# A change to a kernel

A Trainium2 kernel in raw Bass. Each change is traced through the code before it is run; then its result is given, and at the end why.

## The inputs

From the reference program:

~~~python
D_MODEL = 2048
BATCH = 1
SEQ = 256
DEPTH = 1
HEAD_DIM = 128
N_HEADS = D_MODEL // HEAD_DIM
MIX_W = N_HEADS * HEAD_DIM
A_HEADS = 3 * N_HEADS // 8
C_HEADS = N_HEADS // 4
B_HEADS = N_HEADS - A_HEADS - C_HEADS
A_W = A_HEADS * HEAD_DIM
B_W = B_HEADS * HEAD_DIM
C_W = C_HEADS * HEAD_DIM
DIL_PATTERNS = ((128, 1), (512, 4), (2048, 16))
BAND_BLK = 128
NSA_KV = 2
NSA_GROUP = B_HEADS // NSA_KV
KV_W = NSA_KV * HEAD_DIM
CMP_LEN = 32
CMP_STRIDE = 16
SLC_LEN = 64
SLC_TOPN = 8
NSA_WINDOW = 512
FORCE = 1e4
MOBA_BLK = 256
MOBA_TOPK = 3
GATHER_QBLK = 16
REL_BUCKETS = 32
REL_MAX_DIST = 1024
PEER_HEADS = 8
PEER_NKEYS = 128
PEER_EXPERTS = PEER_NKEYS * PEER_NKEYS
PEER_DQ = 256
PEER_TOPK = 16
PEER_TOKBLK = 128
PLE_DIM = 256
EPS = 1e-6
PROJ_SPLITS = (A_W, A_W, A_W, B_W, KV_W, KV_W, KV_W, KV_W, KV_W, KV_W, 3 * B_HEADS, C_W, C_W, C_W)
PROJ_COLS = sum(PROJ_SPLITS)
PROJ_BOUNDS = tuple(int(c) for c in np.cumsum(PROJ_SPLITS)[:-1])
_drawn_inputs = setup_inputs
def setup_inputs(seed: int = 0) -> dict:
    key = jax.random.key(seed)
    k = jax.random.split(key, 20)
    f32 = jnp.float32
    def nrm(kk, shape, scale):
        return jax.random.normal(kk, shape, f32) * scale
    return {
        'x': nrm(k[0], (BATCH, SEQ, D_MODEL), 1.0),
        'p': nrm(k[1], (DEPTH, BATCH, SEQ, PLE_DIM), 1.0),
        'ln_mix': 1.0 + nrm(k[2], (DEPTH, D_MODEL), 0.02),
        'w_in': nrm(k[3], (DEPTH, D_MODEL, PROJ_COLS), D_MODEL ** -0.5),
        'cmp_wk': nrm(k[4], (DEPTH, CMP_LEN, HEAD_DIM, HEAD_DIM), (CMP_LEN * HEAD_DIM) ** -0.5),
        'cmp_wv': nrm(k[5], (DEPTH, CMP_LEN, HEAD_DIM, HEAD_DIM), (CMP_LEN * HEAD_DIM) ** -0.5),
        'cmp_pos': nrm(k[6], (DEPTH, CMP_LEN, HEAD_DIM), 0.1),
        'out_norm': 1.0 + nrm(k[7], (DEPTH, MIX_W), 0.02),
        'w_out': nrm(k[8], (DEPTH, MIX_W, D_MODEL), MIX_W ** -0.5),
        'rel_bias': nrm(k[9], (REL_BUCKETS, N_HEADS), 0.5),
        'ln_ffn': 1.0 + nrm(k[10], (DEPTH, D_MODEL), 0.02),
        'peer_wq': nrm(k[11], (DEPTH, D_MODEL, PEER_HEADS * PEER_DQ), D_MODEL ** -0.5),
        'peer_keys': nrm(k[12], (DEPTH, PEER_HEADS, 2, PEER_NKEYS, PEER_DQ // 2), (PEER_DQ // 2) ** -0.5),
        'peer_u': nrm(k[13], (DEPTH, PEER_EXPERTS, D_MODEL), D_MODEL ** -0.5),
        'peer_v': nrm(k[14], (DEPTH, PEER_EXPERTS, D_MODEL), PEER_HEADS ** -0.5),
        'ln_ple': 1.0 + nrm(k[15], (DEPTH, D_MODEL), 0.02),
        'ple_gate': nrm(k[16], (DEPTH, D_MODEL, D_MODEL), D_MODEL ** -0.5),
        'ple_proj': nrm(k[17], (DEPTH, PLE_DIM, D_MODEL), PLE_DIM ** -0.5),
        'ln_final': 1.0 + nrm(k[18], (D_MODEL,), 0.02),
    }
def setup_inputs(seed=0):
    import zlib
    import numpy as np
    out = dict(_drawn_inputs(seed))
    spreads = {}
    factors = {'out_norm': 2.83, 'ln_ffn': 8.617, 'ln_ple': 64.0, 'ln_final': 8.126}
    for name, (base, spread) in spreads.items():
        noise = np.random.default_rng([zlib.crc32(name.encode()), seed]).standard_normal(out[name].shape)
        drawn = base * np.exp(spread * noise) if base else spread * noise
        out[name] = __import__('jax').numpy.asarray(drawn.astype(out[name].dtype))
    for name, factor in factors.items():
        out[name] = (out[name] * factor).astype(out[name].dtype)
    return out
~~~

## The kernel

This version passes the check below. Parts that the changes do not touch are left out, as marked.

~~~python
import math
import numpy as np
import concourse.bass as bass
from concourse import mybir
SEQ, D, HD = 256, 2048, 128
P = 128
TT = SEQ // P
KT = D // P
A_H, B_H, C_H, KV = 6, 6, 4, 2
NH = A_H + B_H + C_H
GROUP = B_H // KV
GATES = 3 * B_H
CMP_LEN, CMP_STRIDE = 32, 16
NCMP = (SEQ - CMP_LEN) // CMP_STRIDE + 1
NCMP0 = (P - CMP_LEN) // CMP_STRIDE + 1
PEER_H, NKEYS, TOPK = 8, 128, 16
# ... lines 17 to 31 left out
IN_ORDER = [KC // 2, VC // 2, *range(QB // 2, KC // 2), KS // 2, VS // 2, KW // 2, VW // 2,
            *[(u + 2 * n) // 2 for n in range(A_H // 2) for u in (QA, KA, VA)],
            QC // 2, KCC // 2, QC // 2 + 1, KCC // 2 + 1, VCC // 2, VCC // 2 + 1]
AT_GROUP = {g: n for n, g in enumerate(IN_ORDER)}
Q_UNIT = [*range(QA, QA + A_H), *range(QB, QB + B_H), *range(QC, QC + C_H)]
SQ_UNIT = [*range(KA, KA + A_H), *range(KS, KS + B_H), *range(KCC, KCC + C_H)]
CHUNK_K, CHUNK_C = 8, 256
WQ_K, WQ_RING = 4, 8
RING = 4
GRING = 8
# ... lines 42 to 49 stand in the diff
VBODY = 8
TOKB = 4
RLEN = 384
def bias_table():
# ... lines 54 to 63 left out
    count = (dist <= 128).astype(int) + (dist % 4 == 0) + (dist % 16 == 0)
    dilated = np.where((dist >= 0) & (count > 0), np.log(np.maximum(count, 1)), NEG)
# ... lines 66 to 68 left out
def calls():
    out = []
    for h in range(B_H):
        g = h // GROUP
        out.append((QB + h, KS + g, VS + g, A_H + h, A_H + h, "full", 3 * h + 1, True, False))
        out.append((QB + h, KW + g, VW + g, A_H + h, A_H + h, "full", 3 * h + 2, False, False))
        out.append((QB + h, g, g, A_H + h, A_H + h, "cmp", 3 * h, False, True))
    for h in range(A_H):
        out.append((QA + h, KA + h, VA + h, h, h, "full", None, True, True))
# ... lines 78 to 82 left out
        self.eng, self.sem, self.n, self.base = eng, sem, 0, 0
# ... lines 84 to 92 left out
        self.before, self.per_turn = self.n, per_turn
# ... lines 94 to 97 left out
def build(nc, x, p, ln_mix, w_in, cmp_wk, cmp_wv, cmp_pos, out_norm, w_out, rel_bias, ln_ffn, peer_wq,
          peer_keys, peer_u, peer_v, ln_ple, ple_gate, ple_proj, ln_final, table, out):
    fp32, f32r, i32, u32 = mybir.dt.float32, mybir.dt.float32r, mybir.dt.int32, mybir.dt.uint32
# ... lines 101 to 103 left out
    def at(name, offset, shape, dt=fp32):
        return nc.alloc_sbuf_tensor_at(name, shape, dt, offset=base + offset)
    def placer(start):
        cursor = [start]
        def place(name, shape, dt=fp32):
            o = cursor[0]
            cursor[0] += -(-int(np.prod(shape[1:])) * size[dt] // 32) * 32
            return at(name, o, shape, dt)
        return place, cursor
    KB = 1024
    hres = at("hres", 0, [P, TT, D])
# ... lines 115 to 122 left out
    pr = at("pr", 136 * KB, [P, UNITS, SEQ])
# ... lines 124 to 126 left out
    gatest = at("gatest", o_att + 3072, [GATES, SEQ])
# ... lines 128 to 130 left out
    orms = at("orms", 184 * KB, [P, 3, SEQ])
    wqraw = [at(f"wqraw{r}", (40 + 4 * r) * KB, [P, WQ_K, CHUNK_C]) for r in range(6)] + \
        [at(f"wqraw{r}", (152 + 4 * (r - 6)) * KB, [P, WQ_K, CHUNK_C]) for r in range(6, WQ_RING)]
    xf = at("xf", 136 * KB, [P, KT, SEQ])
    fsq = [at(f"fsq{b}", (168 + 2 * b) * KB, [P, TT, CHUNK_C]) for b in range(4)]
    qt = at("qt", 64 * KB, [P, 4, 2, SEQ])
    keyst = at("keyst", 190 * KB, [P, 2 * PEER_H, NKEYS])
    scores = at("scores", 168 * KB, [P, TT * PEER_H, 2, NKEYS])
# ... lines 139 to 142 left out
    ptt = at("ptt", 34 * KB, [P, PLE // P, SEQ])
    spread = at("spread", 32 * KB, [P, TT, NKEYS, P])
# ... lines 145 to 147 left out
    o_spread = [190 * KB, 160 * KB]
    tsl = [at("tsl0", 198 * KB, [P, 3, P]), at("tsl1", 201 * KB, [P, 3, P])]
    hot1 = [[at(f"hot1_{t}_{b}", o_spread[t] + 2 * b * KB, [P, TOKB, NKEYS]) for b in range(HOTS[t])]
# ... lines 151 to 162 stand in the diff
    place, cursor = placer(172 * KB)
    wg = place("wg", [P, KT, GATES])
    wghi = place("wghi", [P, KT, GATES], f32r)
# ... lines 166 to 168 left out
    assert cursor[0] <= 184 * KB
    place, cursor = placer(188 * KB)
# ... lines 171 to 176 left out
    assert cursor[0] <= 200 * KB, cursor[0]
    place, cursor = placer(184 * KB)
    s1 = place("s1", [P, 2, NKEYS])
    s2 = place("s2", [P, 2, NKEYS])
    cand = place("cand", [P, TOPK, TOPK])
    cand2 = place("cand2", [P, TOPK, TOPK])
    pick = place("pick", [P, 2, TOPK, TOPK])
    assert cursor[0] <= 190 * KB
    place, cursor = placer(200 * KB)
    ident = place("ident", [P, P])
    ones = place("ones", [P, P])
    posn = at("posn", 200 * KB + 1024, [CMP_LEN, HD])
    ongn = at("ongn", 200 * KB + 1536, [NH, HD])
    gainn = at("gainn", 200 * KB + 2048, [2 * KT, HD])
    vrow.append(at("vrow_last", cursor[0], [P, VGATH]))
# ... lines 192 to 197 stand in the diff
    ongt = place("ongt", [P, NH])
    valid = place("valid", [P, 1])
    ssq = place("ssq", [P, TT])
    rstd = place("rstd", [P, TT])
# ... lines 202 to 212 stand in the diff
    iota = place("iota", [P, NKEYS])
    expert = [place(f"expert{b}", [P, TOPK], i32) for b in range(2)]
    gsum = [place(f"gsum{b}", [P, 1]) for b in range(2)]
    gexp = [place(f"gexp{b}", [P, TOPK]) for b in range(2)]
    dots = [place(f"dots{b}", [P, TOPK]) for b in range(2)]
    gel = [place(f"gel{b}", [P, TOPK]) for b in range(2)]
# ... lines 219 to 221 left out
    vidx = [place(f"vidx{r}", [P, TT, VBODY // 2], i32) for r in range(2)]
    assert base + cursor[0] <= nc.sbuf_usable_end, (base + cursor[0], nc.sbuf_usable_end)
    SPREAD_BANK = [6, 7, 0, 1]
    banks = nc.alloc_psum_tensor("banks", [P, 8, 512], fp32)
    bank = [banks[:, b, :] for b in range(8)]
    X_BANKS = [(4, 8), (0, 4)]
    v_blocks = [slice(max((b + 1) * VCOL - VGATH, 0), (b + 2) * VCOL - VGATH) for b in range(VBLK)]
# ... lines 229 to 231 left out
    def sem(name):
        return nc.alloc_semaphore(name)
# ... lines 234 to 253 left out
    TURNS_BEFORE = {s: sum(NG[t] // 2 for t in stages[:n]) for n, s in enumerate(stages)}
# ... lines 255 to 272 left out
    hot_ready, hot1_ready = sem("tile0_one_hots"), sem("tile1_even_first_one_hots")
    hot2_ready, idx4_ready = sem("tile1_one_hots"), sem("indices_of_four_tokens")
    spread_mm, spread_sb = [[sem(f"{n}{t}") for t in range(TT)] for n in ("spread_products", "spread_copied")]
# ... lines 276 to 281 stand in the diff
    pt2_mm, pt2_sb, pp_mm, pp_sb = sem("p_transposed"), sem("p_copied"), sem("pp_mm"), sem("pp_sb")
    ple_added, out_sem = sem("ple_added"), sem("out_written")
# ... lines 284 to 289 stand in the diff
    CMP_PARTS = 4
    CALL_AT = {2 * AT_GROUP[VW // 2] + 2 + c: c for c in range(3 * B_H + A_H)}
    CALL_AT |= {2 * AT_GROUP[KCC // 2 + 1] + 1 + n: 3 * B_H + A_H + n for n in range(C_H)}
# ... lines 293 to 299 left out
    for c, call in enumerate(CALLS):
        if call[7]:
            HEAD_ORD[call[4]] = len(HEAD_ORD)
    LAST = {c: call[4] for c, call in enumerate(CALLS) if call[8]}
# ... lines 304 to 311 left out
    SPREADS = P // TOKB
    PER_STEP = SPREADS // PEER_H
    PICK_AT = 13
    V_TURNS = NKEYS // VBODY
# ... lines 316 to 318 left out
    with block:
        @block.sync
        def _(sp):
            for tt in range(TT):
                sp.dma_start(hres[:, tt, :], x[0, tt * P:(tt + 1) * P, :]).then_inc(x_in, 16)
            sp.dma_start(gain[:, :], ln_mix[0:1, :].partition_broadcast(P)).then_inc(gain_in, 16)
            def stream(stage, ngroups, after=None, between=None):
# ... lines 326 to 341 left out
                if stage == "gate":
                    sp.wait_ge(clo_ready, NKEYS)
# ... lines 344 to 349 left out
            for n in range(IN_CHUNKS):
                g, half, r = IN_ORDER[n // 2], n % 2, n % RING
# ... lines 352 to 364 left out
            def x_once_more():
                sp.wait_ge(s_pv, NC_)
                for tt in range(TT):
                    sp.dma_start(hres[:, tt, :], x[0, tt * P:(tt + 1) * P, :]).then_inc(x_in, 16)
# ... lines 369 to 389 left out
            sp.wait_ge(spread_sb[0], SPREADS)
            vview = peer_v[0].rearrange("(c q) d -> q c d", q=P)
            def v_load(c, r):
                sp.dma_start(vraw[r % VRING][:, :], vview[:, bass.ds(c, 1), VGATH:D]
                             .rearrange("q o d -> q (o d)")).then_inc(v_landed[r % VRING], 16)
            for c in range(VBODY):
                if c >= VRING:
                    sp.wait_ge(v_lo_mm, c - VRING + 1)
                v_load(c, c)
            with sp.Fori(1, V_TURNS) as i:
                for r in range(VBODY):
                    sp.wait_ge(v_lo_mm, VBODY * i + r - VRING + 1)
                    v_load(VBODY * i + r, r)
            sp.wait_ge(clo_ready, NKEYS - VRING)
            stream("gate", NG["gate"])
            sp.dma_start(gain[:, :], ln_final[None, :].partition_broadcast(P)).then_inc(gain_in, 16)
            for half in range(2):
                for tt in range(TT):
                    cols = slice(half * D // 2, (half + 1) * D // 2)
                    sp.wait_ge(fin_done[half], (tt + 1) * (half + 1))
                    sp.dma_start(out[0, tt * P:(tt + 1) * P, cols], xn[:, tt, cols]).then_inc(out_sem, 16)
            sp.wait_ge(out_sem, 16 * 2 * TT)
        @block.gpsimd
        def _(pool):
            pool.memset(ident[:, :], 0.0).then_inc(pool_step, 1)
# ... lines 415 to 437 left out
            for kv, unit in ((0, KC), (1, VC)):
                for g in range(KV):
                    a = pr[:, unit + g, :]
                    win = bass.AP(tensor=a.tensor, offset=a.offset, ap=[a.ap[0], [1, CMP_LEN], [CMP_STRIDE, NCMP]])
                    pool.tensor_tensor(xcmp[:, kv, :, g, :], win, post[:, :, None].broadcast_to([P, CMP_LEN, NCMP]),
                                       ALU.add).then_inc(xcmp_ready, 1)
# ... lines 444 to 454 left out
            def unpack(s):
                pool.wait_ge(chosen, 2 * (s + 1))
                pool.nop(nofuse=True)
                pool.tensor_copy(bidxf[:, :, :], bidx[:, :, :]).then_inc(unpacked, 1)
                pool.tensor_copy(topf[:, :, :], topi[:, :, :]).then_inc(unpacked, 1)
# ... lines 460 to 469 left out
            def name_experts(s, b):
# ... lines 471 to 481 left out
                pool.tensor_copy(expert[b][:, :], bidxf[:, 1, :]).then_inc(routed, 1)
# ... lines 483 to 488 left out
            def fetch(pairs, peeled, last=False):
                for b in range(2):
# ... lines 491 to 493 left out
                    for k in range(TOPK):
                        slot = k % GRING
                        if not (peeled and b == 0 and k < GRING):
                            pool.wait_ge(eaten, s * TOPK + k - GRING + 1)
                        pool.nop(nofuse=True)
                        dst = early_rows[slot] if peeled else rows[slot]
                        pool.indirect_dma_start(dst[:, :], None, peer_u[0],
                                                bass.IndirectOffsetOnAxis(ap=expert[b][:, k:k + 1], axis=0))\
# ... lines 502 to 515 left out
            with pool.Fori(1, PAIRS - 1) as i:
                ps.enter(i - 1, 2 * PICK_STEPS)
                fetch(i, False)
# ... lines 519 to 540 stand in the diff
                if not peeled:
                    pool.wait_ge(spread_mm[1], 4 * i + m - 3)
                if not (peeled and m == 0):
                    pool.wait_ge(hot1_ready, TOKB * n)
                pool.tensor_copy(idx4[:, :], tsl[1][:, 0, bass.ds((4 * i + m) * TOKB, TOKB)]).then_inc(idx4_ready, 1)
# ... lines 546 to 550 left out
            pool.wait_ge(tsl_sb[1], 1)
            for m in (0, 2):
                even_first_hots(0, m, True)
# ... lines 554 to 564 stand in the diff
            for g in range(NG["gate"] - 1):
                pool.wait_ge(ple_added, g + 1)
                cols = slice(g * CHUNK_C, (g + 1) * CHUNK_C)
                pool.tensor_tensor(xn[:, :, cols], hres[:, :, cols],
                                   gain[:, None, cols].broadcast_to([P, TT, CHUNK_C]), ALU.mult).then_inc(gained, 1)
        @block.scalar
        def _(act):
            def norm_sums(name):
                act.activation(xn[:, 0, :], hres[:, 0, :], ACT.Square, accum_out=ssq[:, 0:1]).then_inc(norm_sq[name], 1)
                act.wait_ge(norm_root[name], 1)
                act.activation(rstd[:, :], ssq[:, :], ACT.Sqrt).then_inc(norm_root[name], 1)
            def take_hi(name):
                for b in range(8):
                    tt, kb = b // 4, b % 4
                    act.wait_ge(tr_done[name], b + 1)
                    act.copy(xthi[:, 4 * kb:4 * kb + 4, tt * P:(tt + 1) * P],
                             bank[2 + b % 4][:, :].rearrange("p (a t) -> p a t", a=4)).then_inc(tr_hi[name], 1)
            def split_hi(stage, turn, r, peeled):
# ... lines 583 to 585 left out
                act.copy(whi[r % 2][:, :, :], raw[r][:, :, :]).then_inc(hi_ready[stage], 1)
# ... lines 587 to 615 left out
            def gate_weights_hi():
                act.wait_ge(wg_in, 16)
                act.copy(wghi[:, :, :], wg[:, :, :]).then_inc(gate_hi, 1)
# ... lines 619 to 638 left out
            def copy_pt(c):
# ... lines 640 to 643 left out
                act.copy(pts[c % 2][0:rows_, 0:w], bank[4][0:rows_, 0:w]).then_inc(s_pts, 1)
            def head_out(c):
                h = LAST[c]
                act.wait_ge(s_pv, c + 1)
                act.copy(pr[:, Q_UNIT[h], :], bank[6 + HEAD_ORD[h] % 2][:, 0:SEQ]).then_inc(s_ot, 1)
# ... lines 649 to 657 left out
            def y_high(n):
# ... lines 659 to 661 left out
                act.copy(xthi[:, a:b, :], heads(n, Q_UNIT)).then_inc(y_hi, 1)
            split_hi("in", 0, 1, True)
            gate_weights_hi()
            for j in range(IN_CHUNKS + 1):
# ... lines 666 to 672 left out
                if j == GATE_AT:
                    act.wait_ge(gate_mm, 1)
                    act.activation(gatest[:, :], bank[7][0:GATES, 0:SEQ], ACT.Sigmoid).then_inc(gate_sig, 1)
# ... lines 676 to 699 left out
            def row_squares(g):
# ... lines 701 to 703 left out
                cols = slice(g * CHUNK_C, (g + 1) * CHUNK_C)
# ... lines 705 to 725 left out
            def take_queries(g):
# ... lines 727 to 729 left out
                act.copy(qt[:, g % 4, :, :], bank[g % 2][:, :].rearrange("p (u t) -> p u t", u=2)).then_inc(evac["wq"], 1)
# ... lines 731 to 736 left out
            def route_exp(turn, b, peeled):
                s = 2 * turn + b
                act.wait_ge(chosen, 2 * (s + 1))
                act.mul(nbest[:, :], best[:, 0:1], -1.0).then_inc(nbest_ready, 1)
# ... lines 741 to 748 left out
            def copy_x(tt):
                act.copy(xps[tt][:, :], xn[:, tt, :]).then_inc(x_copied, 1)
# ... lines 751 to 754 left out
            def gelu(turn, b):
                act.wait_ge(eaten, (2 * turn + b + 1) * TOPK)
# ... lines 757 to 781 left out
            for k in range(PLE // P):
                act.wait_ge(pt2_mm, k + 1)
                act.copy(ptt[:, k, :], bank[2 + k][:, 0:SEQ]).then_inc(pt2_sb, 1)
            for n in range(8):
                act.wait_ge(pp_mm, n + 1)
                tt, cb = n // 4, n % 4
                act.copy(pp_made[:, tt, cb * 512:(cb + 1) * 512], bank[n % 2][:, :]).then_inc(pp_sb, 1)
# ... lines 789 to 792 left out
            def take_spread(tt, q, m):
                act.wait_ge(spread_mm[tt], q + 1)
                act.copy(spread[:, tt, :, bass.ds(TOKB * q, TOKB)].rearrange("p i t -> p t i"),
                         bank[SPREAD_BANK[m % HOTS[tt]]][:, :].rearrange("p (t i) -> p t i", t=TOKB)).then_inc(spread_sb[tt], 1)
            def tile0_hots(q, m, peeled):
# ... lines 798 to 800 left out
                for c in range(2):
                    for a in range(TOKB):
                        act.activation(h[c][:, a, :], iota[:, :], ACT.Abs, scale=-1.0,
                                       bias=tsl[0][:, c, bass.ds(TOKB * q + a, 1)]).then_inc(hot_dist, 1)
# ... lines 805 to 810 left out
                for a in range(TOKB):
                    act.activation(h[1][:, a, :], h[1][:, a, :], ACT.Copy,
                                   scale=tsl[0][:, 2, bass.ds(TOKB * q + a, 1)]).then_inc(hot_ready, 1)
            def peer(i, spreading, last, first=False):
                for b in range(2):
# ... lines 816 to 819 left out
                    if spreading:
                        q = (2 * (i - HALF) + b) * PER_STEP
                        for m in range(PER_STEP):
                            tile0_hots(q + m, m, first and b == 0)
# ... lines 824 to 827 left out
            with act.Fori(1, HALF) as i:
                peer(i, False, False)
            act.wait_ge(tsl_mm[0], 1)
            act.copy(tsl[0][:, :, :], bank[5][:, 0:3 * P].rearrange("p (a t) -> p a t", a=3)).then_inc(tsl_sb[0], 1)
            act.wait_ge(pp_out, 16)
            act.wait_ge(tsl_sb[0], 1)
            peer(HALF, True, False, first=True)
            with act.Fori(HALF + 1, PAIRS - 1) as i:
# ... lines 836 to 838 left out
            act.copy(tsl[1][:, :, :], bank[5][:, 0:3 * P].rearrange("p (a t) -> p a t", a=3)).then_inc(tsl_sb[1], 1)
            with act.Fori(0, SPREADS // 4) as i:
                for m in range(4):
                    take_spread(1, 4 * i + m, m)
            act.wait_ge(spread_sb[1], SPREADS)
            def v_halves(i, r, peeled=False):
                c = VBODY * i + r
                if not (peeled and r < 2):
                    act.wait_ge(v_lo_mm, c - 1)
                act.copy(chi[r % 2][:, :, :], spread[:, :, bass.ds(c, 1), :].rearrange("p a o t -> p a (o t)"))\
                    .then_inc(chi_ready, 1)
# ... lines 850 to 861 stand in the diff
            act.wait_ge(small_sb, 3)
            for n, blk in enumerate(T_BLOCKS):
                for j in range(2):
                    act.wait_ge(tr_done["ple"], 2 * n + j + 1)
                    for u in range(2):
                        k = 4 * blk + 2 * j + u
# ... lines 868 to 874 stand in the diff
            act.wait_ge(norm_root["ple"], 1)
            act.activation(rstd[:, :], ssq[:, :], ACT.Sqrt).then_inc(norm_root["ple"], 1)
            act.wait_ge(norm_done["ple"], 1)
            def group_squares(group):
                cols = bass.ds(group * CHUNK_C, CHUNK_C)
                for tt in range(TT):
                    act.activation(squares[:, tt, cols], hres[:, tt, cols], ACT.Square,
                                   accum_out=ssqs[:, tt, bass.ds(group, 1)]).then_inc(ple_sq, 1)
            def sigmoid_out(group, parity):
                act.wait_ge(mm_done["gate"], 2 * group + 2)
                first = isinstance(group, int) and group == 0
                if not first:
                    act.wait_ge(ple_added, group)
                for tt in range(TT):
                    cols = slice(tt * CHUNK_C, (tt + 1) * CHUNK_C)
                    act.activation(sig[parity][:, cols], bank[parity][:, cols], ACT.Sigmoid, scale=rstd[:, tt:tt + 1])\
                        .then_inc(evac["gate"], 1)
                if not first:
# ... lines 893 to 904 left out
        def _(dve):
# ... lines 906 to 916 left out
            def norm_piece(name, b):
                tt, cols = b // 4, slice(b % 4 * 512, (b % 4 + 1) * 512)
                dve.scalar_tensor_tensor(out=xn[:, tt, cols], in0=hres[:, tt, cols], scalar=rstd[:, tt:tt + 1],
                                         in1=gain[:, cols], op0=ALU.mult, op1=ALU.mult).then_inc(norm_done[name], 1)
            def take_lo(name, b):
                tt, kb = b // 4, b % 4
                dve.wait_ge(tr_hi[name], b + 1)
                dst = (slice(None), slice(4 * kb, 4 * kb + 4), slice(tt * P, (tt + 1) * P))
                dve.tensor_tensor(xtlo[dst], bank[2 + b % 4][:, :].rearrange("p (a t) -> p a t", a=4),
                                  xthi[dst].bitcast(fp32), ALU.subtract).then_inc(tr_lo[name], 1)
# ... lines 927 to 1057 left out
            def add_mixer(group, parity):
# ... lines 1059 to 1061 left out
                cols = bass.ds(group * CHUNK_C, CHUNK_C)
# ... lines 1063 to 1111 left out
            def split_pairs(s):
                st.wait()
                dve.tensor_scalar(bidx[:, 0, :], bestj[:, :], 4, None, ALU.logical_shift_right).then_inc(chosen, 1)
                dve.tensor_scalar(bidx[:, 1, :], bestj[:, :], TOPK - 1, None, ALU.bitwise_and).then_inc(chosen, 1)
            ROUTE_STEPS = 2 + 2 + 3 + 1 + 3 + 1
            def tile1_hots(i, m, peeled):
# ... lines 1118 to 1120 left out
                if m % 2:
                    dve.tensor_tensor(hot1[1][m][:, :, :], iota[:, None, :].broadcast_to([P, TOKB, NKEYS]),
                                      tsl[1][:, 0, bass.ds(TOKB * q, TOKB)][:, :, None]
                                      .broadcast_to([P, TOKB, NKEYS]), ALU.is_equal).then_inc(hot2_ready, 1)
                for a in range(TOKB):
                    t = TOKB * q + a
                    dve.tensor_scalar(hot2[1][m][:, a, :], iota[:, :], tsl[1][:, 1, bass.ds(t, 1)],
                                      tsl[1][:, 2, bass.ds(t, 1)], ALU.is_equal, ALU.mult).then_inc(hot2_ready, 1)
# ... lines 1129 to 1136 left out
            def peer_step(turn, b, tt, first=False, last=False, ring=rows):
                s = 2 * turn + b
                for k in range(TOPK):
                    dve.wait_ge(fetched[k % GRING], (s * (TOPK // GRING) + k // GRING + 1) * 16)
# ... lines 1141 to 1164 left out
            dve.tensor_scalar(ssq[:, :], ssq[:, :], 1.0 / D, EPS, ALU.mult, ALU.add).then_inc(norm_root["ffn"], 1)
# ... lines 1166 to 1199 left out
            with dve.Fori(1, SPREADS // 4) as i:
                for m in range(4):
                    tile1_hots(i, m, False)
            dve.wait_ge(spread_sb[1], SPREADS)
            def use_v_row(i, r, tt, peeled):
                n = TT * r + tt
                dve.wait_ge(fetched[n % VROWS], 16 * (U_FETCHES + TT * VBODY // VROWS * i + n // VROWS + 1))
                if not (peeled and r == 0):
                    dve.wait_ge(v_used, TT * VBODY * i + n - TT + 1)
                dve.scalar_tensor_tensor(out=hres[:, tt, 0:VGATH], in0=vrow[n % VROWS][:, :],
                                         scalar=slot_coef[:, bass.ds(VBODY * i + r + tt * SLOTS, 1)],
                                         in1=hres[:, tt, 0:VGATH], op0=ALU.mult, op1=ALU.add).then_inc(v_used, 1)
            def v_lows(i, r, peeled=False):
                c = VBODY * i + r
                dve.wait_ge(chi_ready, c + 1)
                if not (peeled and r < 2):
                    dve.wait_ge(v_hi_mm, c - 1)
                dve.tensor_tensor(clo[r % 2][:, :, :], spread[:, :, bass.ds(c, 1), :].rearrange("p a o t -> p a (o t)"),
# ... lines 1218 to 1224 stand in the diff
                v_lows(0, r, True)
# ... lines 1226 to 1236 stand in the diff
                    for u in range(2):
                        k = 4 * blk + 2 * j + u
                        dve.wait_ge(tr_hi["ple"], 4 * n + 2 * j + 2)
                        dve.scalar_tensor_tensor(out=xtlo[:, k, :], in0=bank[T_BANKS[n % 2][j]][:, u * SEQ:(u + 1) * SEQ],
                                                 scalar=gaint[:, 1, k:k + 1], in1=xthi[:, k, :].bitcast(fp32),
                                                 op0=ALU.mult, op1=ALU.subtract).then_inc(tr_lo["ple"], 1)
            def ple_root():
                dve.wait_ge(norm_sq["ple"], TT)
                dve.tensor_scalar(ssq[:, :], ssq[:, :], 1.0 / D, EPS, ALU.mult, ALU.add).then_inc(norm_root["ple"], 1)
                dve.wait_ge(norm_root["ple"], 2)
                dve.reciprocal(rstd[:, :], rstd[:, :]).then_inc(norm_done["ple"], 1)
            def add_ple(group, parity):
                dve.wait_ge(evac["gate"], TT * group + TT)
                cols = bass.ds(group * CHUNK_C, CHUNK_C)
                g = sig[parity][:, :].rearrange("p (t c) -> p t c", t=TT)
                st.did(dve.tensor_tensor(g, g, pp[:, :, cols], ALU.mult))
                st.wait()
                dve.tensor_tensor(hres[:, :, cols], hres[:, :, cols], g, ALU.add).then_inc(ple_added, 1)
# ... lines 1255 to 1281 left out
            dve.tensor_scalar(ssq[:, :], ssq[:, :], 1.0 / D, EPS, ALU.mult, ALU.add).then_inc(fin_root, 1)
# ... lines 1283 to 1293 left out
        def _(pe):
# ... lines 1295 to 1305 left out
            def chunk(stage, i, r, peeled):
# ... lines 1307 to 1312 left out
                for k in range(CHUNK_K):
                    kk = r % 2 * CHUNK_K + k
                    for u in range(2):
                        cols = slice(u * P, (u + 1) * P)
                        start = r % 2 == 0 and k == 0 and u == 0
                        stop = r % 2 == 1 and k == CHUNK_K - 1
                        hi, lo = whi[r % 2], wlo[r % 2]
                        dst = acc[:, u * SEQ:(u + 1) * SEQ]
                        parts = [(xthi[:, kk, cols], hi[:, k, :]), (xthi[:, kk, cols], lo[:, k, :]),
                                 (xtlo[:, kk, cols], hi[:, k, :])]
                        for n, (a, b) in enumerate(parts):
                            last = pe.matmul(dst, a, b, start=start and n == 0, stop=stop and n == 2,
                                             skip_group_check=True)
# ... lines 1326 to 1339 left out
            pe.transpose(bank[6][:, 0:CMP_LEN], posn[:, :], ident[0:CMP_LEN, 0:CMP_LEN]).then_inc(small_tr, 1)
            pe.transpose(bank[6][:, CMP_LEN:CMP_LEN + NH], ongn[:, :], ident[0:NH, 0:NH]).then_inc(small_tr, 1)
# ... lines 1342 to 1345 left out
            def in_chunk(j):
                n, half = j // 2, j % 2
                g, acc, hi, lo = IN_ORDER[n], bank[n % 2], whi[j % 2], wlo[j % 2]
# ... lines 1349 to 1351 left out
                for k in range(CHUNK_K):
                    kk = half * CHUNK_K + k
                    for u in range(2):
                        cols = slice(u * P, (u + 1) * P)
# ... lines 1356 to 1413 left out
            def score(c):
# ... lines 1415 to 1417 left out
                dst = bank[2 + c % 2]
# ... lines 1419 to 1430 left out
            def transpose_probs(c):
# ... lines 1432 to 1435 left out
                dst, pr_, dg = bank[4], pb[c % 3], diag[c % 2]
# ... lines 1437 to 1444 left out
            def values(c):
                _, _, v, _, h, kind, _, first, final = CALLS[c]
# ... lines 1447 to 1454 left out
                dst, pt = bank[6 + n % 2], pts[c % 2]
                if kind == "full":
                    pe.matmul(dst[:, 0:SEQ], pr[:, v, 0:P], pt[:, 0:SEQ], start=first, stop=False,
                              skip_group_check=True)
                    last = pe.matmul(dst[:, P:SEQ], pr[:, v, P:SEQ], pt[:, SEQ:RLEN], start=False, stop=final,
                                     skip_group_check=True)
                else:
                    pe.matmul(dst[:, 0:P], vcm[0:NCMP0, v, :], pt[0:NCMP0, 0:P], start=False, stop=False,
                              skip_group_check=True)
                    last = pe.matmul(dst[:, P:SEQ], vcm[0:NCMP, v, :], pt[0:NCMP, P:SEQ], start=False, stop=final,
                                     skip_group_check=True)
# ... lines 1466 to 1569 left out
            def transpose_slots(tt):
                pe.wait_ge(coef_ready, (tt + 1) * PEER_H)
                cols = slice(tt * SLOTS, (tt + 1) * SLOTS)
                for a, src in enumerate((slot_idx[:, 0, cols], slot_idx[:, 1, cols], slot_coef[:, cols])):
                    last = pe.transpose(bank[5][:, a * P:(a + 1) * P], src, ident[:, :])
                last.then_inc(tsl_mm[tt], 1)
            def spread_group(tt, i, m, peeled):
# ... lines 1577 to 1584 left out
                if not peeled:
                    pe.wait_ge(spread_sb[tt], q + 1 - HOTS[tt])
# ... lines 1587 to 1590 left out
            for tt in range(TT):
                transpose_slots(tt)
                for m in range(HOTS[tt]):
                    spread_group(tt, 0, m, True)
# ... lines 1595 to 1601 stand in the diff
                    if x is clo[r % 2]:
# ... lines 1603 to 1617 stand in the diff
            for r in range(VBODY):
                v_products(0, r, first=r == 0)
            with pe.Fori(1, V_TURNS - 1) as i:
                for r in range(VBODY):
                    v_products(i, r)
            for r in range(VBODY - 1):
                v_products(V_TURNS - 1, r)
            pe.wait_ge(vhi_ready, NKEYS)
# ... lines 1626 to 1643 stand in the diff
                    for u in range(2):
                        k = 4 * blk + 2 * j + u
                        for tt in range(TT):
# ... lines 1647 to 1653 stand in the diff
         "peer_wq", "peer_keys", "peer_u", "peer_v", "ln_ple", "ple_gate", "ple_proj", "ln_final"]
def kernel(**inputs):
    import concourse.bacc as bacc
# ... lines 1657 to 1659 left out
    for name in NAMES:
        a = np.ascontiguousarray(inputs[name])
        arrays[f"{name}_dram"] = a
        args.append(nc.dram_tensor(f"{name}_dram", a.shape, mybir.dt.from_np(a.dtype), kind="ExternalInput").ap())
    arrays["table_dram"] = bias_table()
    args.append(nc.dram_tensor("table_dram", arrays["table_dram"].shape, mybir.dt.float32, kind="ExternalInput").ap())
    args.append(nc.dram_tensor("out_dram", (1, SEQ, D), mybir.dt.float32, kind="ExternalOutput").ap())
# ... lines 1667 to 1669 left out
~~~

## The check

Each version is built for the chip and then run in the instruction-level simulator with its race detector on. The run must end, and the outputs must be finite and agree with the reference within bounds. A version can fail by a data race, a semaphore race, a deadlock, NaN or inf, wrong values, a read of memory that it has not written, or a refusal by the build. The simulator fills memory that was never written with NaN and refuses most reads of bytes that still belong to an earlier tile.

## Change 1, to the kernel above

~~~diff
--- before.py
+++ after.py
@@ -42,8 +42,10 @@
 SLOTS = PEER_H * TOPK
 VBLK = 3
 VCOL = 512
-VGATH = 576
+VGATH = 704
+VPLAIN = 128
 VDENSE = D - VGATH
+VSPLIT = VDENSE - VPLAIN
 PIECE = 64
 VRING = 4
 VROWS = 8
@@ -151,12 +153,16 @@
             for t in range(TT)]
     hot2 = [[at(f"hot2_{t}_{b}", o_spread[t] + 2 * (HOTS[t] + b) * KB, [P, TOKB, NKEYS]) for b in range(HOTS[t])]
             for t in range(TT)]
-    vraw = [at(f"vraw{r}", (176 + 6 * r) * KB, [P, VDENSE]) for r in range(VRING)]
-    vlo = [at(f"vlo{r}", (176 + 6 * r) * KB, [P, VDENSE], f32r) for r in range(VRING)]
-    vhi = [at(f"vhi{b}", (160 + 6 * b) * KB, [P, VDENSE], f32r) for b in range(2)]
-    chi = [at(f"chi{b}", (172 + b) * KB, [P, TT, P], f32r) for b in range(2)]
-    clo = [at(f"clo{b}", (174 + b) * KB, [P, TT, P], f32r) for b in range(2)]
-    vrow = [at(f"vrow{r}", 16 * KB + 4 * VGATH * r, [P, VGATH]) for r in range(VROWS - 1)]
+    vraw = [at(f"vraw{r}", (176 * KB + 256) + 4 * VDENSE * r, [P, VDENSE]) for r in range(VRING)]
+    vlo = [at(f"vlo{r}", (176 * KB + 256) + 4 * VDENSE * r + 4 * VPLAIN, [P, VSPLIT], f32r) for r in range(VRING)]
+    vhi = [at(f"vhi{b}", 160 * KB + 4 * VSPLIT * b, [P, VSPLIT], f32r) for b in range(2)]
+    chi = [at(f"chi{b}", (172 + b) * KB + 256, [P, TT, P], f32r) for b in range(2)]
+    clo = [at(f"clo{b}", (174 + b) * KB + 256, [P, TT, P], f32r) for b in range(2)]
+    vrow = [at(f"vrow{r}", 16 * KB + 4 * VGATH * r, [P, VGATH]) for r in range(5)]
+    vrow.append(at("vrow5", 160 * KB + 8 * VSPLIT, [P, VGATH]))
+    vrow.append(at("vrow6", 176 * KB + 256 + 4 * VRING * VDENSE, [P, VGATH]))
+    vplain = at("vplain", 16 * KB, [P, TT * P])
+    assert 8 * VSPLIT + 4 * VGATH + 16 * P * TT <= 16 * KB + 256 and 4 * VRING * VDENSE + 4 * VGATH <= 24 * KB - 256
     pp = at("pp", 136 * KB, [P, TT, D])
     squares = at("squares", 160 * KB, [P, TT, D])
     sig = [at(f"sig{b}", (152 + 2 * b) * KB, [P, TT * CHUNK_C]) for b in range(2)]
@@ -192,6 +198,11 @@
     slot_idx = place("slot_idx", [P, 2, TT * SLOTS])
     top = place("top", [P, 2, TOPK])
     topi = place("topi", [P, 2, TOPK], u32)
+    topf = place("topf", [P, 2, TOPK])
+    best = place("best", [P, TOPK])
+    bestj = place("bestj", [P, TOPK], u32)
+    bidx = place("bidx", [P, 2, TOPK], u32)
+    bidxf = place("bidxf", [P, 2, TOPK])
     slot_row = place("slot_row", [P, TT * SLOTS], i32)
     slot_coef = place("slot_coef", [P, TT * SLOTS])
     post = place("post", [P, CMP_LEN])
@@ -202,11 +213,6 @@
     negmax = [place(f"negmax{b}", [P, TT]) for b in range(2)]
     zsum = [place(f"zsum{b}", [P, TT]) for b in range(2)]
     rz = [place(f"rz{b}", [P, TT]) for b in range(2)]
-    topf = place("topf", [P, 2, TOPK])
-    best = place("best", [P, TOPK])
-    bestj = place("bestj", [P, TOPK], u32)
-    bidx = place("bidx", [P, 2, TOPK], u32)
-    bidxf = place("bidxf", [P, 2, TOPK])
     picked = place("picked", [P, 2, TOPK])
     row4 = place("row4", [P, TOPK])
     nbest = place("nbest", [P, 1])
@@ -276,6 +282,7 @@
     v_landed = [sem(f"v_landed{r}") for r in range(VRING)]
     chi_ready, clo_ready, vhi_ready, vlo_ready = sem("chi_ready"), sem("clo_ready"), sem("vhi_ready"), sem("vlo_ready")
     v_hi_mm, v_lo_mm = sem("v_hi_products"), sem("v_lo_products")
+    vplain_mm, vplain_sb, vplain_tr = sem("plain_columns_done"), sem("plain_columns_copied"), sem("plain_columns_transposed")
     vidx_ready, v_used = sem("vidx_ready"), sem("v_rows_used")
     U_FETCHES = PEER_H * TT * TOPK // GRING
     coef_ready, pp_out, pp_in, p_in = sem("coef_ready"), sem("pp_out"), sem("pp_in"), sem("p_in")
@@ -284,6 +291,7 @@
     fin_root, v_final, sums_added = sem("final_root"), sem("v_last_products"), sem("v_sums_added")
     ple_sq, gained, fin_done = sem("ple_squares"), sem("gain_applied"), [sem(f"final_half{h}") for h in range(2)]
     T_BLOCKS = (0, 1, 2, 3)
+    FIRST_OVER_HOTS = (5, 6, 7)
     T_BANKS = [(6, 7), (2, 5)]
     CALLS = calls()
     NC_ = len(CALLS)
@@ -519,22 +527,27 @@
             ps.leave(PAIRS - 2)
             fetch(PAIRS - 1, False, last=True)
             pieces = peer_v[0].rearrange("e (f c) -> (e f) c", c=PIECE)
-            def v_fetch(i, half, first=False):
+            by_tile = slot_row[:, :].rearrange("p (t s) -> p t s", t=TT)
+            def v_index(i, half):
+                pool.tensor_copy(vidx[half][:, :, :], by_tile[:, :, bass.ds(VBODY * i + half * VBODY // 2, VBODY // 2)])\
+                    .then_inc(vidx_ready, 1)
+            def v_fetch(i, half, first=False, last=False):
                 idx, count = vidx[half], VBODY // 2
                 c0 = VBODY * i + half * count
-                by_tile = slot_row[:, :].rearrange("p (t s) -> p t s", t=TT)
-                pool.tensor_copy(idx[:, :, :], by_tile[:, :, bass.ds(c0, count)]).then_inc(vidx_ready, 1)
                 pool.wait_ge(vidx_ready, 2 * i + half + 1)
                 pool.nop(nofuse=True)
                 for j in range(TT * count):
-                    if first and vrow[j] is vrow[-1]:
+                    if first and j in FIRST_OVER_HOTS:
                         pool.wait_ge(hot2_ready, (2 * TOKB + 1) * SPREADS // 2)
-                    if not first:
-                        pool.wait_ge(v_used, TT * c0 + j - VROWS + 1)
+                        pool.wait_ge(spread_sb[1], SPREADS)
+                    if not first and j % TT == 0:
+                        pool.wait_ge(v_used, TT * c0 + j + TT - VROWS)
                         pool.nop(nofuse=True)
                     pool.indirect_dma_start(vrow[j][:, :], None, pieces,
                                             bass.IndirectOffsetOnAxis(ap=idx[:, j % TT, j // TT:j // TT + 1], axis=0))\
                         .then_inc(fetched[j], 16)
+                    if j == VROWS - TT and not (last and half == 1):
+                        v_index(i + half, 1 - half)
             pool.wait_ge(eaten, PEER_STEPS * TOPK)
             def even_first_hots(i, m, peeled):
                 n = 2 * i + m // 2
@@ -554,11 +567,14 @@
             with pool.Fori(1, SPREADS // 4) as i:
                 for m in (0, 2):
                     even_first_hots(i, m, False)
+            v_index(0, 0)
             v_fetch(0, 0, first=True)
             v_fetch(0, 1)
-            with pool.Fori(1, V_TURNS) as i:
+            with pool.Fori(1, V_TURNS - 1) as i:
                 v_fetch(i, 0)
                 v_fetch(i, 1)
+            v_fetch(V_TURNS - 1, 0, last=True)
+            v_fetch(V_TURNS - 1, 1, last=True)
             pool.wait_ge(clo_ready, NKEYS)
             split_first_lo("gate")
             pool.wait_ge(gain_in, 48)
@@ -850,12 +866,15 @@
                 act.wait_ge(v_landed[r % VRING], 16 * (VBODY // VRING * i + r // VRING + 1))
                 if not (peeled and r < 2):
                     act.wait_ge(v_hi_mm, c - 1)
-                act.copy(vhi[r % 2][:, :], vraw[r % VRING][:, :]).then_inc(vhi_ready, 1)
+                act.copy(vhi[r % 2][:, :], vraw[r % VRING][:, VPLAIN:]).then_inc(vhi_ready, 1)
             for r in range(VBODY):
                 v_halves(0, r, True)
             with act.Fori(1, V_TURNS) as i:
                 for r in range(VBODY):
                     v_halves(i, r)
+            act.wait_ge(v_used, TT * (NKEYS - VROWS // TT) + 1)
+            act.wait_ge(vplain_mm, 1)
+            act.copy(vplain[:, :], bank[6][:, 0:SEQ]).then_inc(vplain_sb, 1)
             act.wait_ge(clo_ready, NKEYS)
             for r in range(2):
                 split_hi("gate", 0, r, True)
@@ -868,7 +887,7 @@
                         act.activation(xthi[:, k, :], bank[T_BANKS[n % 2][j]][:, u * SEQ:(u + 1) * SEQ], ACT.Copy,
                                        scale=gaint[:, 1, k:k + 1]).then_inc(tr_hi["ple"], 1)
             act.wait_ge(v_used, TT * SLOTS)
-            act.wait_ge(sums_added, TT * VBLK)
+            act.wait_ge(sums_added, TT * (VBLK + 1))
             for tt in range(TT):
                 act.activation(squares[:, tt, :], hres[:, tt, :], ACT.Square, accum_out=ssq[:, tt:tt + 1])\
                     .then_inc(norm_sq["ple"], 1)
@@ -1218,7 +1237,7 @@
                                   chi[r % 2][:, :, :].bitcast(fp32), ALU.subtract).then_inc(clo_ready, 1)
                 use_v_row(i, r, 0, peeled)
                 dve.wait_ge(vhi_ready, c + 1)
-                dve.tensor_tensor(vlo[r % VRING][:, :], vraw[r % VRING][:, :], vhi[r % 2][:, :].bitcast(fp32),
+                dve.tensor_tensor(vlo[r % VRING][:, :], vraw[r % VRING][:, VPLAIN:], vhi[r % 2][:, :].bitcast(fp32),
                                   ALU.subtract).then_inc(vlo_ready, 1)
                 use_v_row(i, r, 1, peeled)
             for r in range(VBODY):
@@ -1226,11 +1245,18 @@
             with dve.Fori(1, V_TURNS) as i:
                 for r in range(VBODY):
                     v_lows(i, r)
-            for n, b in enumerate(range(VBLK)):
+            for b in range(VBLK):
+                lo = max(v_blocks[b].start, VPLAIN)
                 for tt in range(TT):
-                    dve.wait_ge(v_final, TT * n + tt + 1)
-                    cols = hres[:, tt, VGATH + v_blocks[b].start:VGATH + v_blocks[b].stop]
-                    dve.tensor_tensor(cols, cols, bank[tt * VBLK + VBLK - 1 - b][:, 0:v_blocks[b].stop - v_blocks[b].start], ALU.add).then_inc(sums_added, 1)
+                    dve.wait_ge(v_final, TT * b + tt + 1)
+                    cols = hres[:, tt, VGATH + lo:VGATH + v_blocks[b].stop]
+                    dve.tensor_tensor(cols, cols, bank[tt * VBLK + VBLK - 1 - b][:, lo - v_blocks[b].start:v_blocks[b].stop - v_blocks[b].start],
+                                      ALU.add).then_inc(sums_added, 1)
+                if b == 0:
+                    dve.wait_ge(vplain_tr, 1)
+                    for tt in range(TT):
+                        cols = hres[:, tt, VGATH:VGATH + VPLAIN]
+                        dve.tensor_tensor(cols, cols, bank[7][:, tt * P:(tt + 1) * P], ALU.add).then_inc(sums_added, 1)
             dve.wait_ge(small_sb, 3)
             for n, blk in enumerate(T_BLOCKS):
                 for j in range(2):
@@ -1595,7 +1621,16 @@
                 with pe.Fori(1, SPREADS // HOTS[tt]) as i:
                     for m in range(HOTS[tt]):
                         spread_group(tt, i, m, False)
-            def v_products(i, r, first=False, final=False):
+            def v_block(tt, b):
+                cols = v_blocks[b]
+                lo = max(cols.start, VPLAIN)
+                bk = bank[tt * VBLK + VBLK - 1 - b]
+                return bk[:, lo - cols.start:cols.stop - cols.start], slice(lo - VPLAIN, cols.stop - VPLAIN)
+            def v_plain(i, r, first=False, stop=False):
+                return pe.matmul(bank[6][:, 0:SEQ], vraw[r % VRING][:, 0:VPLAIN],
+                                 spread[:, :, bass.ds(VBODY * i + r, 1), :].rearrange("p a o t -> p a (o t)"),
+                                 start=first, stop=stop, skip_group_check=True)
+            def v_products(i, r, first=False):
                 c = VBODY * i + r
                 pe.wait_ge(vhi_ready, c + 1)
                 for x in (chi[r % 2], clo[r % 2]):
@@ -1603,15 +1638,16 @@
                         pe.wait_ge(clo_ready, c + 1)
                     for tt in range(TT):
                         for b in range(VBLK):
-                            last = pe.matmul(bank[tt * VBLK + VBLK - 1 - b][:, 0:v_blocks[b].stop - v_blocks[b].start], x[:, tt, :],
-                                             vhi[r % 2][:, v_blocks[b]],
-                                             start=first and x is chi[0], stop=False, skip_group_check=True)
+                            dst, cols = v_block(tt, b)
+                            last = pe.matmul(dst, x[:, tt, :], vhi[r % 2][:, cols], start=first and x is chi[0],
+                                             stop=False, skip_group_check=True)
                 last.then_inc(v_hi_mm, 1)
+                v_plain(i, r, first=first)
                 pe.wait_ge(vlo_ready, c + 1)
                 for tt in range(TT):
                     for b in range(VBLK):
-                        last = pe.matmul(bank[tt * VBLK + VBLK - 1 - b][:, 0:v_blocks[b].stop - v_blocks[b].start], chi[r % 2][:, tt, :],
-                                         vlo[r % VRING][:, v_blocks[b]], start=False, stop=final,
+                        dst, cols = v_block(tt, b)
+                        last = pe.matmul(dst, chi[r % 2][:, tt, :], vlo[r % VRING][:, cols], start=False, stop=False,
                                          skip_group_check=True)
                 last.then_inc(v_lo_mm, 1)
             pe.wait_ge(spread_sb[1], SPREADS)
@@ -1626,18 +1662,23 @@
             pe.wait_ge(clo_ready, NKEYS)
             pe.wait_ge(vlo_ready, NKEYS)
             r = VBODY - 1
+            v_plain(V_TURNS - 1, r, stop=True).then_inc(vplain_mm, 1)
             for b in range(VBLK):
-                cols = v_blocks[b]
                 for tt in range(TT):
+                    dst, cols = v_block(tt, b)
                     for n, (x, v) in enumerate(((chi, vhi[r % 2]), (clo, vhi[r % 2]), (chi, vlo[r % VRING]))):
-                        last = pe.matmul(bank[tt * VBLK + VBLK - 1 - b][:, 0:cols.stop - cols.start], x[r % 2][:, tt, :], v[:, cols], start=False,
-                                         stop=n == 2, skip_group_check=True)
+                        last = pe.matmul(dst, x[r % 2][:, tt, :], v[:, cols], start=False, stop=n == 2,
+                                         skip_group_check=True)
                     last.then_inc(v_final, 1)
+                if b == 0:
+                    pe.wait_ge(vplain_sb, 1)
+                    for tt in range(TT):
+                        last = pe.transpose(bank[7][:, tt * P:(tt + 1) * P], vplain[:, tt * P:(tt + 1) * P], ident[:, :])
+                    last.then_inc(vplain_tr, 1)
             for n, blk in enumerate(T_BLOCKS):
                 if n == 0:
                     pe.wait_ge(v_used, TT * SLOTS)
-                else:
-                    pe.wait_ge(sums_added, TT * n)
+                pe.wait_ge(sums_added, TT * (max(n, 1) + 1))
                 if n >= 2:
                     pe.wait_ge(tr_lo["ple"], 4 * (n - 1))
                 for j in range(2):
@@ -1647,7 +1688,7 @@
                             last = pe.transpose(bank[T_BANKS[n % 2][j]][:, u * SEQ + tt * P:u * SEQ + (tt + 1) * P],
                                                 hres[:, tt, k * P:(k + 1) * P], ident[:, :])
                     last.then_inc(tr_done["ple"], 1)
-            pe.wait_ge(sums_added, TT * VBLK)
+            pe.wait_ge(sums_added, TT * (VBLK + 1))
             pe.wait_ge(tr_lo["ple"], KT // 2)
             run("gate")
 NAMES = ["x", "p", "ln_mix", "w_in", "cmp_wk", "cmp_wv", "cmp_pos", "out_norm", "w_out", "rel_bias", "ln_ffn",
~~~

### Trace

1. The hunks, in order.
 - Constants: `VGATH` 576→704, new `VPLAIN = 128`, so `VDENSE` is 1344 and `VSPLIT` 1216.
 - Addresses: `vraw`, `vlo`, `vhi`, `chi`, `clo`, `vrow` are re-laid and `vplain` is new.
 - `topf` to `bidxf` move up, in front of `slot_row`.
 - Semaphores `vplain_mm`, `vplain_sb`, `vplain_tr`, and `FIRST_OVER_HOTS`.
 - Pool: `v_index` is split from `v_fetch`, and waits come in pairs.
 - ACT: `vhi` copies only the split columns; one copy of bank 6 to `vplain`.
 - DVE: `vlo` is narrowed; sums use banks 0-5 and 7, with 8 increments of `sums_added`.
 - PE: `v_block`, `v_plain` into bank 6, transposes into bank 7, new waits.

2. Blocks. `v_blocks` gives 0:320, 320:832, 832:1344. With `lo = max(cols.start, VPLAIN)`, `v_block` gives bank columns 128:320, 0:512, 0:512 and `vhi` columns 0:192, 192:704, 704:1216. The DVE adds go to `hres` 832:1024, 1024:1536, 1536:2048, and the plain part to 704:832. Gathered rows cover 0:704, eleven 64-wide pieces. Every column is covered once.

3. Bytes.
 - `vhi` runs from 163840 to 173568. `vrow5` ends at 176384, where `chi[0]` starts (172 KB + 256). `clo[1]` ends at 180480, where `vraw0` starts.
 - Four rows of 5376 end at 201984; `vrow6` ends at 204800 = 200 KB, where `ident` starts. Both assertion sums meet their bounds: 16640 and 24320.
 - `vrow0..4` end at 30464, below 32 KB, where `spread` starts.

4. `vrow_last` is placed at the cursor without advancing it, so it covers the next 2816 bytes. Those are `slot_idx` 2048, `top` 128, `topi` 128, `topf` 128, `best` 64, `bestj` 64, `bidx` 128, `bidxf` 128: 2816 exactly. `slot_row`, still read by `v_index`, lies just past it. The small buffers were moved, not added, so the total does not grow. The list order is 0-4, 5, 6, then `vrow_last` as 7.

5. Can the first fetches overwrite live data? `vrow5` lies on tile 1's `hot2` (168-176 KB), `vrow6` on tile 0's hots and `tsl0`, and `vrow7` on `tsl1` and the routing buffers. Rows 5, 6 and 7 wait for `hot2_ready` at 9·32/2 = 144; DVE gives 9 increments per two groups, so that is all of them. They also wait for `spread_sb[1]` at 32, after the last PE product and after ACT's earlier hot work. Rows 0-4 stay inside the 16-32 KB range the old first fetches filled without a wait.

6. Index buffers. `v_index(0, 0)` makes `vidx_ready` 1 and `v_fetch(0,0)` waits for 1. At `j == 6` it runs `v_index(0, 1)`. `v_fetch(0,1)` waits for 2, and at j = 6 runs `v_index(1, 0)`, overwriting `vidx[0]`. Have the DMAs that read it finished? At j = 6 the wait was `v_used` ≥ 8+6+2-8 = 8, so rows 0-7 were used, and DVE had waited for their `fetched`. In a middle turn, half 0, j = 6 waits for 16i, which covers all earlier fetches. The last turn makes `v_index(15, 1)` and no more. Indices are never missing.

7. Paired row waits. For j even, rows n and n+1 (n = 2·c0+j) replace n-8 and n-7, so n-6 uses are needed. The line asks for `TT * c0 + j + TT - VROWS` = n-6. DVE needs row n only after using n-7, so no cycle arises.

8. `v_plain` operands. `vraw[:, 0:VPLAIN]` and `spread` are both fp32, SBUF, K = 128; the output is 128×256 in bank 6. PE has waited for `vhi_ready` c+1, which ACT raises after `v_landed` and its own read. `vlo` begins 4·128 bytes into the slot, so the plain columns survive. A reload waits for `v_lo_mm`, raised after `v_plain`; the Trainium skill's tensor engine page says matmuls start and complete in program order. The rhs is three-dimensional against a flat output of the same 256 elements; no printed line forbids it.

9. Bank flags. The first `v_plain` has start=True and clears bank 6; the rest accumulate, and the tail's key 127 stops. Keys 0-126 come from the loops, 127 from the tail: 128 terms. Bank 6's last spread product was copied before `spread_sb[1]` reached 32. Bank 7 receives two fp32 transposes at columns 0:128 and 128:256; clearing bits leaves the first one's data, as the PSUM page states.

10. `vplain` shares `vrow0`. ACT waits for `v_used` ≥ 2·124+1 = 249, whose last use is row 248, slot 0; no later fetch takes slot 0. It then waits for `vplain_mm`. PE waits for `vplain_sb` after the first final blocks, and ACT's waits do not depend on those blocks. Nothing circular appears.

11. Tail counts. DVE raises `sums_added` to 2 for banks 2 and 5, to 4 after bank 7, then 6 and 8. PE waits for 4, 4, 6, 8. Block 0 reuses banks 6 and 7: bank 6 was released by `vplain_sb`, bank 7 by the count of 4. Block 1 reads `hres` 512:1024 and writes banks 2 and 5, both finished at 4. Blocks 2 and 3 need columns up to 1536 and 2048: 6 and 8. `squares` over `vhi`, `vrow5`, `chi` and `clo` waits for all 256 uses and all 8 sums.

12. Who overwrites `spread` while PE now reads it? `clo_ready` = 128 needs `chi_ready` = 128, which ACT raises after `v_lo_mm` ≥ 126, and that puts `v_plain` ≤ 125 behind it; keys 126 and 127 may be unread. ACT's gate splits follow its `vplain_mm` wait. SP's printed waits are `sp.wait_ge(clo_ready, NKEYS - VRING)` before `stream("gate")` and `sp.wait_ge(clo_ready, NKEYS)` inside the stream. Keys 126 and 127 occupy 95-96 KB and 159-160 KB. `pp` (136-152) and `sig` (152-156) miss both. The placement of `raw` is left out; `wqraw` at 40-64 KB suggests a ring below 64 KB but does not prove it. This stays open as a risk, not a finding.

13. Weighing. Sizes, counts, banks and ring waits agree. The riskiest new access is PE's last `spread` read against SP's gate loads; ACT's side is closed by `act.wait_ge(vplain_mm, 1)`, while SP's side depends on an unprinted address. Should it fail, a data race is the likeliest form. The printed lines show no fault, so a pass is forecast.

Verdict before the run: it passes the check (chance of passing: 69 in 100).

### Result

The version passed the check. It also gave the right result on a Trainium2 chip.

## Why change 1 passed

A near version failed with a data race:

~~~text
PsumBankConflict: PSUM bank conflict (core 0): Activation READ(banks) and the earlier PE WRITE(banks) both use PSUM bank 2, partitions 0-31, and nothing orders them: the earlier instruction is PE instruction #6467 and engine Activation is only synchronized with PE instructions through #6464.
Prior Instruction I-11322 :  PE Matmult out=[dt.float32@banks_set+1152:[[4096, 128], [1, 192]]] in=[dt.float32r@vlo3_131_set:[[1216, 128], [1, 192]], dt.float32r@chi1_135_set:[[256, 128], [1, 128]]] start_tensor_calc=False stop_tensor_calc=True tile_size=(128, 128) tile_position=(0, 0)  update:S[v_last_products]++1
[cut]
~~~

From that version to this one (the hunks that bear on the fault; 2 others are left out):

~~~diff
--- before.py
+++ after.py
@@ -875,5 +875,5 @@
             act.wait_ge(v_used, TT * (NKEYS - VROWS // TT) + 1)
             act.wait_ge(vplain_mm, 1)
-            act.copy(vplain[:, :], bank[VBLK - 1][:, SEQ:2 * SEQ]).then_inc(vplain_sb, 1)
+            act.copy(vplain[:, :], bank[6][:, 0:SEQ]).then_inc(vplain_sb, 1)
             act.wait_ge(clo_ready, NKEYS)
             for r in range(2):
@@ -1628,7 +1628,7 @@
                 return bk[:, lo - cols.start:cols.stop - cols.start], slice(lo - VPLAIN, cols.stop - VPLAIN)
             def v_plain(i, r, first=False, stop=False):
-                return pe.matmul(bank[VBLK - 1][:, SEQ:2 * SEQ], vraw[r % VRING][:, 0:VPLAIN],
+                return pe.matmul(bank[6][:, 0:SEQ], vraw[r % VRING][:, 0:VPLAIN],
                                  spread[:, :, bass.ds(VBODY * i + r, 1), :].rearrange("p a o t -> p a (o t)"),
-                                 start=False, stop=stop, skip_group_check=True)
+                                 start=first, stop=stop, skip_group_check=True)
             def v_products(i, r, first=False):
                 c = VBODY * i + r
@@ -1643,5 +1643,5 @@
                                              stop=False, skip_group_check=True)
                 last.then_inc(v_hi_mm, 1)
-                v_plain(i, r)
+                v_plain(i, r, first=first)
                 pe.wait_ge(vlo_ready, c + 1)
                 for tt in range(TT):
~~~

The easiest place to break is the moment ACT copies the plain sums out of PSUM: the wait on `vplain_mm` orders ACT after the last `v_plain` only, while PE goes straight on to the final products. What keeps it right is the bank: `act.copy(vplain[:, :], bank[6][:, 0:SEQ])` reads a bank that those products, which use banks 0-5, do not touch. The next writer of bank 6 is transpose block 0, behind `pe.wait_ge(vplain_sb, 1)`.

The near version put the sums in `bank[VBLK - 1][:, SEQ:2 * SEQ]`, which is bank 2, also the destination for `tt` 0, `b` 0. The message names a PE matmul at +1152, bank 2 column 128, 192 columns, updating `v_last_products`: the third final product there. ACT was ordered only through #6464, three earlier, likely the stopping `v_plain`. Its copy could thus meet a PE write in that bank.

The PSUM skill page gives the rule: different engines must not access one bank and quadrant at once, whichever bytes they take. Here even columns 256:320 coincide, so the near version's sums would likely also mix (not run). Bank 6 needs its own `start=first`, which the `v_products` call now passes.

The trace in hindsight. The forecast was right. Step 11 decided it: "bank 6 was released by `vplain_sb`", with steps 1 and 9 placing the plain sums in bank 6 and the other sums in 0-5. The trace did not ask outright whether ACT's copy could meet the final products, and step 13 named the `spread` read as the riskiest instead. Step 12 is incomplete where it gives `wqraw` at 40-64 KB as a hint of a ring below 64 KB: that is six of its eight slots, and `wqraw6` and `wqraw7` stand at 152-160 KB, over the 159-160 KB that it asks about. Recounted: 16640 and 24320 bytes, 144 hot increments, 249 uses, waits 4, 4, 6, 8. Step 12 rested on left-out lines: the gate ring's addresses and stream waits. The run reported no race there and the chip gave the right result, but the addresses stay unseen.

To carry over. When an accumulator is moved into PSUM and another engine copies it out, check that nothing PE issues after the signalling matmul writes that bank before the copy is awaited; disjoint columns in the bank would not suffice.
